# A change to a kernel

A Trainium2 kernel in Tile. Each change is traced through the code before it is run; then its result is given, and at the end why.

## The inputs

From the reference program:

~~~python
D_MODEL = 1024
BATCH = 1
SEQ = 1024
DEPTH = 1
D_CONV = D_MODEL // 2
D_POOL = D_MODEL // 2
D_SC = D_MODEL // 2
CONV_A_K = 31
SC_K = 3
POOL_WINDOWS = (2, 4, 8, 16)
N_POOL_GROUPS = len(POOL_WINDOWS)
POOL_GROUP_DIM = D_POOL // N_POOL_GROUPS
POOL_OUT_DIM = D_MODEL // N_POOL_GROUPS
MAX_WINDOW = max(POOL_WINDOWS)
N_BRANCH = 3
PROJ_SPLITS = (D_CONV, 2 * D_CONV, 2 * D_CONV + D_POOL, 2 * D_CONV + D_POOL + D_SC,
               2 * D_CONV + D_POOL + 2 * D_SC, 2 * D_CONV + D_POOL + 3 * D_SC)
D_IN_PROJ = 2 * D_CONV + D_POOL + 3 * D_SC + N_BRANCH * D_MODEL
N_MEM = 256
XATTN_HEADS = 4
XATTN_HEAD_DIM = D_MODEL // XATTN_HEADS
MOE_GROUPS = 4
EXPERTS_PER_GROUP = 4
N_EXPERTS = MOE_GROUPS * EXPERTS_PER_GROUP
EXPERT_TOP_K = 2
D_EXPERT = D_MODEL // 4
EPS = 1e-6
kernel_name = "hybrid_gated_conv_pool_shortconv_hiermoe"
~~~

The reference program's inputs, by name, type and shape:

~~~text
x: float32 [1, 1024, 1024]
mem: float32 [1, 256, 1024]
norm_mix_g: float32 [1, 1024]
w_in: float32 [1, 1024, 6144]
conv_a_w: float32 [1, 31, 512]
conv_a_b: float32 [1, 512]
ln_a_g: float32 [1, 512]
ln_a_b: float32 [1, 512]
w_a_out: float32 [1, 512, 1024]
w_pool_grp: float32 [1, 4, 128, 256]
pool_scale: float32 [1, 1024]
conv_c_w: float32 [1, 3, 512]
w_c_out: float32 [1, 512, 1024]
w_o: float32 [1, 1024, 1024]
norm_x_g: float32 [1, 1024]
norm_mem_g: float32 [1, 1024]
w_xq: float32 [1, 1024, 1024]
w_xkv: float32 [1, 1024, 2048]
w_xo: float32 [1, 1024, 1024]
norm_ffn_g: float32 [1, 1024]
w_rg: float32 [1, 1024, 4]
b_rg: float32 [1, 4]
w_re: float32 [1, 1024, 16]
b_re: float32 [1, 16]
w_e_gate: float32 [1, 16, 1024, 256]
w_e_up: float32 [1, 16, 1024, 256]
w_e_down: float32 [1, 16, 256, 1024]
norm_f_g: float32 [1024]
~~~

## The kernel

This version passes the check below. Parts that the changes do not touch are left out, as marked.

~~~python
from contextlib import ExitStack
import concourse.bass as bass
import concourse.tile as tile
from concourse import mybir
from concourse.bass import ds
from concourse.masks import make_identity
from concourse._compat import with_exitstack
F32 = mybir.dt.float32
F32R = mybir.dt.float32r
I32 = mybir.dt.int32
AF = mybir.ActivationFunctionType
OP = mybir.AluOpType
AX = mybir.AxisListType
PSUM = bass.MemoryType.PSUM
DRAM = bass.MemoryType.DRAM
P = 128
D = 1024
S = 1024
KD = D // P
NT = S // P
NMEM = 256
NH = 4
NE = 16
# ... lines 24 to 27 left out
BIG = 1e30
YBLK = NE * P
NBLK = S // P
CW = {}
_off = 0
for _n, _w in (("conv_w", 4 * TAPS), ("conv_b", 4), ("ln_g", 4), ("ln_b", 4), ("pool_s", 8),
               ("conv_c", 12), ("gx", 8), ("gf", 8), ("cinv", 64)):
# ... lines 35 to 37 left out
class Split:
    def __init__(self, hi, lo):
        self.hi = hi
        self.lo = lo
    def __getitem__(self, i):
        return Split(self.hi[i], self.lo[i])
def mm3(nc, outs, lhs, rhs, first, last):
    for o, r in zip(outs, rhs):
        nc.tensor.matmul(o, lhsT=lhs.hi, rhs=r.hi, start=first, stop=False)
    for o, r in zip(outs, rhs):
        nc.tensor.matmul(o, lhsT=lhs.hi, rhs=r.lo, start=False, stop=False)
    for o, r in zip(outs, rhs):
        nc.tensor.matmul(o, lhsT=lhs.lo, rhs=r.hi, start=False, stop=last)
class Stream:
    def __init__(self, nc, raw_pool, raw_tag, rings, items, queue):
        self.nc = nc
        self.raw_pool = raw_pool
# ... lines 55 to 60 stand in the diff
        self.got = {}
        self.n_dma = 0
        self.n_split = 0
    def load_to(self, n):
        n = min(n, len(self.items))
        while self.n_dma < n:
            i = self.n_dma
            src = self.items[i][0]
            r = self.raw_pool.tile([P, D], F32, tag=self.raw_tag, bufs=self.raw_bufs, name=f"raw{i}")
            r = r[:, :src.shape[1]]
            self.queue.dma_start(r, src)
            self.raw[i] = r
            self.n_dma += 1
    def split_to(self, n):
        n = min(n, len(self.items))
        self.load_to(n)
# ... lines 77 to 83 stand in the diff
            w = raw.shape[1]
            hi = hi[:, :w]
            lo = lo[:, :w]
            g = self.items[i][1]
            if g is None:
                nc.scalar.copy(hi, raw)
                nc.vector.tensor_tensor(lo, raw, hi.bitcast(F32), op=OP.subtract)
            else:
                nc.scalar.activation(hi, raw, AF.Copy, scale=g)
                nc.vector.scalar_tensor_tensor(lo, raw, g, hi.bitcast(F32), op0=OP.mult, op1=OP.subtract)
            self.got[i] = Split(hi, lo)
            self.n_split += 1
    def get(self, i):
        self.split_to(i + 1)
        return self.got[i]
@with_exitstack
def kernel_body(ctx: ExitStack, tc: tile.TileContext, x, mem, rows, cols, w_in, w_ac,
                             w_pool, w_o, w_qT, w_kv, w_xo, w_r, b_r, w_e, out, dump=None):
    nc = tc.nc
    ctx.enter_context(tc.manual_schedule())
    pe, act, dve, pool_e = nc.tensor, nc.scalar, nc.vector, nc.gpsimd
    dram = ctx.enter_context(tc.tile_pool(name="dram", bufs=1, space=DRAM))
    a_d = dram.tile([KD, P, D], F32, name="a_d")
# ... lines 107 to 112 stand in the diff
    sm = ctx.enter_context(tc.tile_pool(name="sm", bufs=2, space=PSUM))
    small = ctx.enter_context(tc.tile_pool(name="small", bufs=3))
    def acc_tile(name):
        t = acc.tile([P, D], F32, tag="acc", name=name)
        return t
    def halves(ap):
# ... lines 119 to 123 left out
    def col(name, i=0):
        c = CW[name] + i
        return colt[:, c:c + 1]
    def rstd_of(ss, name):
        v = small.tile([P, 1], F32, tag="v", name=f"v_{name}")
        l = small.tile([P, 1], F32, tag="l", name=f"l_{name}")
        y = small.tile([P, 1], F32, tag="y", name=f"y_{name}")
        q = small.tile([P, 1], F32, tag="q", name=f"q_{name}")
        r = small.tile([P, 1], F32, tag="r", name=f"r_{name}")
        dve.tensor_scalar(v, ss, 1.0 / D, EPS, op0=OP.mult, op1=OP.add)
        act.activation(y, v, AF.Sqrt)
        dve.reciprocal(y, y)
        dve.scalar_tensor_tensor(q, y, v, y, op0=OP.mult, op1=OP.mult)
        dve.tensor_scalar(q, q, -0.5, 1.5, op0=OP.mult, op1=OP.add)
        dve.tensor_tensor(r, q, y, op=OP.mult)
        return r
    def sumsq(src, junk, name):
        ss = small.tile([P, 1], F32, tag="ss", name=f"ss_{name}")
        act.activation(junk, src, AF.Square, accum_out=ss)
        return ss
    def transposes(src, name, n=8):
        ps = acc_tile(f"tr_{name}")
        for k in range(n):
            pe.transpose(ps[:, k * P:(k + 1) * P], src[:, k * P:(k + 1) * P], ident)
        return ps
    def split_into(dst, src):
        act.copy(dst.hi, src)
        dve.tensor_tensor(dst.lo, src, dst.hi.bitcast(F32), op=OP.subtract)
    def k8(ap):
        return ap.rearrange("p (k c) -> p k c", k=8)
    mix = ExitStack()
    hpool = mix.enter_context(tc.tile_pool(name="hpool", bufs=1, reuse_waits="tile"))
    hT = Split(hpool.tile([P, KD, S], F32R, name="hTh"), hpool.tile([P, KD, S], F32R, name="hTl"))
    wpool = mix.enter_context(tc.tile_pool(name="wpool", bufs=3, reuse_waits="tile"))
    pre = ExitStack()
    pp = pre.enter_context(tc.tile_pool(name="pp", bufs=1, reuse_waits="tile"))
    memT = Split(pp.tile([P, KD, NMEM], F32R, name="memTh"), pp.tile([P, KD, NMEM], F32R, name="memTl"))
    kT = Split(pp.tile([P, KD, NMEM], F32R, name="kTh"), pp.tile([P, KD, NMEM], F32R, name="kTl"))
    vT = Split(pp.tile([P, KD, NMEM], F32R, name="vTh"), pp.tile([P, KD, NMEM], F32R, name="vTl"))
    g_mem = pp.tile([P, D], F32, name="g_mem")
    g_mix = pp.tile([P, D], F32, name="g_mix")
    xr = {}
    def load_rows(key, src):
        t = pp.tile([P, D], F32, tag="xr", bufs=3, name=f"xr_{key}")
        xr[key] = t
        return t, src
    for i in range(2):
        t, s = load_rows(f"m{i}", mem[i * P:(i + 1) * P, :])
        nc.sync.dma_start(t, s)
    items = [(w_kv[i], None) for i in range(16)] + [(w_qT[i], None) for i in range(8)] \
# ... lines 174 to 184 stand in the diff
        xn = pp.tile([P, D], F32, tag="xn", bufs=2, name=f"xn_{key}")
        xn_of[key] = (xn, sumsq(xr[key], xn, key))
    def prep_scale(key, g):
        xn, ss = xn_of[key]
        dve.scalar_tensor_tensor(xn, xr[key], rstd_of(ss, key), g, op0=OP.mult, op1=OP.mult)
    def prep_tr(key):
        xn, _ = xn_of[key]
        xn_of[key] = transposes(xn, key)
    def prep_ev(key, dst):
        split_into(dst, k8(xn_of.pop(key)))
    def x_load(i):
        t, s = load_rows(i, x[i * P:(i + 1) * P, :])
        pool_e.dma_start(t, s)
# ... lines 198 to 201 left out
    st.split_to(1)
# ... lines 203 to 207 left out
    st.split_to(2)
    st.load_to(4)
    x_load(1)
    xparts = []
    for i in range(NT):
        def part0(i=i):
            if i + 2 < NT:
# ... lines 215 to 220 left out
    def xstep():
        if xparts:
            xparts.pop(0)()
    for c in range(16):
        st.load_to(c + 4)
        st.split_to(c + 3)
# ... lines 227 to 230 left out
        for k in range(KD):
            mm3(nc, [o], w[:, k * P:(k + 1) * P], [memT[:, k, :]], k == 0, k == KD - 1)
        xstep()
        if c % 4 == 3:
            dst = (kT if c < 8 else vT)[:, (c % 8) - 3:(c % 8) + 1, :]
            split_into(dst, ps.rearrange("p (f m) -> p f m", f=4))
    for h in range(NH):
        st.load_to(16 + 2 * h + 5)
        w = [st.get(16 + 2 * h), st.get(16 + 2 * h + 1)]
        st.split_to(16 + 2 * h + 3)
        for g in range(2):
            ps = acc_tile(f"A{h}_{g}")
# ... lines 243 to 246 left out
            ev = pp.tile([P, 4, NMEM], F32, tag="ev", bufs=2, name=f"Aev{h}_{g}")
            xstep()
            act.copy(ev, ps.rearrange("p (i m) -> p i m", i=4))
            nc.sync.dma_start(a_d[4 * g:4 * g + 4, :, h * NMEM:(h + 1) * NMEM].rearrange("i p m -> p i m"), ev)
            if g == 0:
                st.split_to(16 + 2 * h + 4)
    mst_items = []
    W_ITEM = {}
    def add_item(key, ap):
        W_ITEM[key] = len(mst_items)
        mst_items.append((ap, None))
# ... lines 258 to 280 left out
    for j in range(KD):
        h, mt = divmod(j, 2)
        w = [st.get(24 + 2 * h), st.get(24 + 2 * h + 1)]
        if mt == 0:
            st.load_to(24 + 2 * h + 5)
            st.split_to(24 + 2 * h + 3)
        else:
            st.split_to(24 + 2 * h + 4)
        if j == 6:
            mst.load_to(1)
        if j == 7:
            mst.load_to(2)
            mst.split_to(1)
        ps = acc_tile(f"VW{j}")
# ... lines 295 to 297 left out
        ev = pp.tile([P, D], F32, tag="ev", bufs=2, name=f"VWev{j}")
        xstep()
        act.copy(ev, ps)
        nc.sync.dma_start(vw_d[j], ev)
    while xparts:
        xstep()
    pre.close()
    if dump:
        dump("hTh", hT.hi.bitcast(F32))
        dump("hTl", hT.lo.bitcast(F32))
    mg_pool = ctx.enter_context(tc.tile_pool(name="mg", bufs=1, side="right", reuse_waits="tile"))
    merged = mg_pool.tile([P, KD, S], F32, name="merged")
    apool = ExitStack()
    ap_ = apool.enter_context(tc.tile_pool(name="convp", bufs=1, side="right", reuse_waits="tile"))
    mp = mix.enter_context(tc.tile_pool(name="mp", bufs=1, reuse_waits="tile"))
    def tmp_tile(name, w=D):
        t = mp.tile([P, D + PADP], F32, tag="tmp", bufs=4, name=name)
        return t[:, :w]
    fillers = []
    def fill(n):
        for _ in range(n):
            if fillers:
                fillers.pop(0)()
    conv = [ap_.tile([P, S], F32, name=f"conv{i}") for i in range(4)]
    def queue_conv(i, glu):
        def tap0():
            dve.tensor_scalar(conv[i], glu[:, 0:S], col("conv_w", i * TAPS), col("conv_b", i),
                              op0=OP.mult, op1=OP.add)
        fillers.append(tap0)
        for k in range(1, TAPS):
            fillers.append(lambda k=k: dve.scalar_tensor_tensor(
                conv[i], glu[:, k:k + S], col("conv_w", i * TAPS + k), conv[i], op0=OP.mult, op1=OP.add))
    steps = []
    def proj(key, ev, nfill):
        def mm():
            w = mst.get(W_ITEM[key])
            ps = acc_tile(f"ps_{key[1]}")
            for k in range(KD):
                mm3(nc, halves(ps), w[:, k * P:(k + 1) * P],
                    [hT[:, k, 0:512], hT[:, k, 512:1024]], k == 0, k == KD - 1)
            return ps
        steps.append((W_ITEM[key], mm, ev, nfill))
    sig = {}
    def ev_sig(key):
        def f(ps):
            t = tmp_tile(f"sig{key}")
# ... lines 344 to 346 left out
    def stage_a(i):
        proj(("in", T_AG + i), ev_sig(("a", i)), 5)
        def ev(ps):
            glu = ap_.tile([P, PADA + S], F32, tag="glu", bufs=2, name=f"glu{i}")
            pool_e.memset(glu[:, 0:PADA], 0.0)
            dve.tensor_tensor(glu[:, PADA:PADA + S], ps, sig.pop(("a", i)), op=OP.mult)
            queue_conv(i, glu)
        proj(("in", T_AV + i), ev, 5)
    def stage_p(g):
        w = 2 << g
        bh = mp.tile([P, S], F32R, tag="bh", bufs=4, name=f"ph{g}")
        bl = mp.tile([P, S], F32R, tag="bl", bufs=4, name=f"pl{g}")
        pooled = Split(bh, bl)
        def ev_u(ps):
            u = tmp_tile(f"u{g}", D + PADP)
            pool_e.memset(u[:, 0:PADP], 0.0)
# ... lines 363 to 366 left out
            while sh < w:
                nx = tmp_tile(f"s{g}_{sh}", D + PADP)
                dve.tensor_tensor(nx[:, lo + sh:], s[:, lo + sh:], s[:, lo:D + PADP - sh], op=OP.add)
# ... lines 370 to 372 left out
            r = tmp_tile(f"pool{g}")
            dve.scalar_tensor_tensor(r, s[:, PADP:], 1.0 / w, u[:, PADP:], op0=OP.mult, op1=OP.subtract)
            c0 = CW["cinv"] + g * 16
            dve.tensor_tensor(r[:, 0:16], s[:, PADP:PADP + 16], colt[:, c0:c0 + 16], op=OP.mult)
            dve.tensor_tensor(r[:, 0:16], r[:, 0:16], u[:, PADP:PADP + 16], op=OP.subtract)
# ... lines 378 to 381 left out
        for q in range(2):
# ... lines 383 to 388 left out
            def ev(ps, j=j):
                dve.scalar_tensor_tensor(merged[:, j, :], ps, col("pool_s", j), sig.pop(("p", j)),
                                         op0=OP.mult, op1=OP.mult)
            steps.append((W_ITEM[("pool", g)], mm, ev, 0))
    cbr = []
    def stage_c1(i):
        loc = {}
        def ev_x(ps):
            t = tmp_tile(f"cx{i}")
            act.copy(t, ps)
            loc["x"] = t
        def ev_c(ps):
            p = tmp_tile(f"cp{i}", 2 + S)
            pool_e.memset(p[:, 0:2], 0.0)
            dve.tensor_tensor(p[:, 2:2 + S], ps, loc["x"], op=OP.mult)
            c = tmp_tile(f"cc{i}")
# ... lines 405 to 411 left out
            b = Split(mp.tile([P, S], F32R, tag="bh", bufs=4, name=f"cbh{i}"),
                      mp.tile([P, S], F32R, tag="bl", bufs=4, name=f"cbl{i}"))
# ... lines 414 to 418 left out
    def stage_out(br, tg, j, bvec):
# ... lines 420 to 427 left out
        def ev(ps):
# ... lines 429 to 433 left out
    def ln_queue():
# ... lines 435 to 450 left out
        def f_sq(i):
            q = tmp_tile(f"lnsq{i}")
# ... lines 453 to 455 left out
            else:
                dve.tensor_tensor(loc["t"], loc["t"], q, op=OP.add)
        def f_rstd(h):
            var = loc["var", h]
            if h == 0:
                loc["y"] = tmp_tile("lny")
            y = loc["y"][:, h * 512:(h + 1) * 512]
            act.activation(y, var, AF.Sqrt, bias=epst)
            dve.reciprocal(y, y)
        def f_newton(h):
            var = loc["var", h]
            if h == 0:
                loc["q"] = tmp_tile("lnq")
            y = loc["y"][:, h * 512:(h + 1) * 512]
            q = loc["q"][:, h * 512:(h + 1) * 512]
            dve.scalar_tensor_tensor(q, var, EPS, y, op0=OP.add, op1=OP.mult)
            dve.tensor_tensor(q, q, y, op=OP.mult)
            dve.tensor_scalar(q, q, -0.5, 1.5, op0=OP.mult, op1=OP.add)
# ... lines 474 to 476 left out
        def f_silu():
            for i in range(4):
                act.activation(conv[i], conv[i], AF.Silu, scale=col("ln_g", i), bias=col("ln_b", i))
        fillers.append(f_sum)
        fillers.append(lambda: f_add(2))
        fillers.append(lambda: f_add(3))
        for h in range(2):
            fillers.append(lambda h=h: f_red(h, "mean"))
        for i in range(4):
            for h in range(2):
                fillers.append(lambda i=i, h=h: f_cen(i, h))
        for i in range(4):
            fillers.append(lambda i=i: f_sq(i))
        for h in range(2):
            fillers.append(lambda h=h: f_red(h, "var"))
        fillers.append(lambda: (f_rstd(0), f_rstd(1)))
        for h in range(2):
            fillers.append(lambda h=h: f_newton(h))
        for i in range(4):
            fillers.append(lambda i=i: f_z(i))
        fillers.append(f_silu)
# ... lines 498 to 509 left out
    def split_s():
        fill(len(fillers))
        for i in range(4):
            b = Split(mp.tile([P, S], F32R, tag="bh", bufs=4, name=f"sh{i}"),
                      mp.tile([P, S], F32R, tag="bl", bufs=4, name=f"sl{i}"))
            split_into(b, conv[i])
            sbr.append(b)
    a_items = [(w_o[k], None) for k in range(KD)] + [(a_d[k], col("gx", k)) for k in range(KD)] \
        + [(vw_d[k], None) for k in range(KD)] + [(w_e[e, q], None) for e in range(NE) for q in range(6)]
    for n, (wi, mm, ev, nf) in enumerate(steps):
# ... lines 520 to 522 left out
        if n == s_at + 1:
            split_s()
            apool.close()
            w0p = ctx.enter_context(tc.tile_pool(name="w0p", bufs=1, side="right", reuse_waits="tile"))
            ast = Stream(nc, wpool, "raw", [(w0p, "wh3", "wl3", 3)], a_items, nc.sync)
        if n in (s_at + 6, s_at + 9, s_at + 12):
            ast.split_to((n - s_at) // 3 - 1)
        ahead = max(s[0] for s in steps[:n + 3])
        mst.load_to(ahead + 2)
        mst.split_to(ahead + 1)
        ps = mm()
        fill(nf)
        ev(ps)
# ... lines 536 to 590 stand in the diff
    def act_split(name):
        return Split(atp.tile([P, KD, P], F32R, tag="ah", bufs=2, name=f"ah{name}"),
                     atp.tile([P, KD, P], F32R, tag="al", bufs=2, name=f"al{name}"))
    def slot(t):
        return merged[:, :, t * P:(t + 1) * P]
    live = {}
    def post_norm(ps, t, key):
        dve.tensor_tensor(x1[:, t, :], ps, x1[:, t, :], op=OP.add)
        xn = row_tile(f"xn{key}{t}")
        ss = sumsq(x1[:, t, :], xn, f"{key}{t}")
        return xn, rstd_of(ss, f"{key}{t}")
    def post_w(ps, t):
        xn, r = post_norm(ps, t, "w")
        dve.tensor_scalar(xn, x1[:, t, :], r, None, op0=OP.mult)
        live["w", t] = xn
    def tr_back(key, t):
        ps = transposes(live.pop((key, t)), f"{key}{t}")
        act.copy(slot(t), k8(ps))
    def post_s(ps, t):
        sc = 1.0 / 16.0
        mx = sml.tile([P, NH], F32, tag="mx", name=f"mx{t}")
        sums = sml.tile([P, NH], F32, tag="sums", name=f"sums{t}")
        pr = row_tile(f"pr{t}")
        dve.tensor_reduce(mx, ps.rearrange("p (h m) -> p h m", h=NH), axis=AX.X, op=OP.max)
        dve.tensor_scalar(mx, mx, -sc, None, op0=OP.mult)
        for h in range(NH):
            sl = slice(h * NMEM, (h + 1) * NMEM)
            act.activation(pr[:, sl], ps[:, sl], AF.Exp, scale=sc, bias=mx[:, h:h + 1],
                           accum_out=sums[:, h:h + 1])
        dve.reciprocal(sums, sums)
        for h in range(NH):
            sl = slice(h * NMEM, (h + 1) * NMEM)
            dve.tensor_scalar(pr[:, sl], pr[:, sl], sums[:, h:h + 1], None, op0=OP.mult)
        live["s", t] = pr
# ... lines 625 to 630 stand in the diff
        q = sml.tile([P, NE], F32, tag="fm", name=f"fm_{name}")
        qm = sml.tile([P, 1], F32, tag="fmm", name=f"fmm_{name}")
        dve.tensor_reduce(mx, vals, axis=AX.X, op=OP.max)
        dve.scalar_tensor_tensor(q[:, :n], vals, mx, desc[:, :n], op0=OP.is_equal, op1=OP.mult)
        dve.tensor_reduce(qm, q[:, :n], axis=AX.X, op=OP.max)
        dve.tensor_scalar(sel, q[:, :n], qm, None, op0=OP.is_equal)
    def v_tr(t):
        ps = transposes(x1[:, t, :], f"v{t}")
        tT = row_tile(f"tT{t}")
        act.copy(tT, ps)
        live["vt", t] = tT
    def v_logits(t):
        tT = live.pop(("vt", t))
        pr = sm.tile([P, 512], F32, tag="sm", name=f"rt{t}")
        for k in range(KD):
# ... lines 646 to 653 stand in the diff
        mlf = ml.rearrange("p g e -> p (g e)")
# ... lines 655 to 675 stand in the diff
            dve.tensor_scalar(si, s[:, t, :], rowid[:, k, t:t + 1], None, op0=OP.mult)
            ohs.append((oh, si))
        live["oh", t] = ohs
    def v_slots(t):
        ohs = live.pop(("oh", t))
        pi = sm.tile([P, 512], F32, tag="sm", name=f"pi{t}")
        for b in range(2):
            for k, (oh, si) in enumerate(ohs):
                pe.matmul(pi[:, b * NE:(b + 1) * NE], lhsT=oh[:, b * P:(b + 1) * P], rhs=si, start=k == 0, stop=k == 1)
        dve.tensor_tensor(idxf.rearrange("p b e -> p (b e)"), idxf.rearrange("p b e -> p (b e)"),
                          pi[:, 0:2 * NE], op=OP.add)
    posts = [post_w, post_s, post_v]
    mids = {}
    for t in range(NT):
        mids[t + 1, 1] = [lambda t=t: tr_back("w", t)]
        mids[8 + t + 1, 1] = [lambda t=t: tr_back("s", t)]
    for t in range(NT):
        g = 16 + t
        for key, f in (((g + 1, 0), v_tr), ((g + 1, 1), v_logits), ((g + 2, 0), v_rank), ((g + 2, 1), v_slots)):
            mids.setdefault(key, []).append(lambda t=t, f=f: f(t))
    def mid(g, h):
        for f in mids.get((g, h), []):
            f()
    splits = {}
    def act_split_of(g):
# ... lines 701 to 706 stand in the diff
        stage, t = divmod(g, 8)
        a = splits.pop(g)
        ps = acc_tile(f"at{g}")
        w = [ast.get(stage * 8 + k) for k in range(KD)]
        act_split_of(g + 1)
        for k in range(KD):
            mm3(nc, halves(ps), a[:, k, :], halves(w[k]), k == 0, k == KD - 1)
# ... lines 714 to 727 stand in the diff
    v_slots(6)
    v_rank(7)
# ... lines 730 to 765 stand in the diff
    def gather(e, b):
        dst = mslot("x")
# ... lines 768 to 773 stand in the diff
    def x_ev(ps, dst, h):
        split_into(dst[:, 4 * h:4 * h + 4, :], k8(ps)[:, 4 * h:4 * h + 4, :])
    def gate_up(xs, w, name):
        ps = sm.tile([P, 512], F32, tag="sm", name=f"gu{name}")
        for k in range(KD):
            c0 = (k % 2) * 512
# ... lines 780 to 786 stand in the diff
    def act_tr0(sg, name):
        ps = sm.tile([P, 512], F32, tag="sm", name=f"at{name}")
        for f in range(2):
# ... lines 790 to 797 stand in the diff
        for f in range(2):
            mm3(nc, [ps[:, h * 512:(h + 1) * 512]], aT[:, f * P:(f + 1) * P],
                [w[4 + f][:, h * 512:(h + 1) * 512]], f == 0, f == 1)
    def y_out(ps, rows_i):
        ys = mslot("y")
# ... lines 803 to 811 stand in the diff
        dve.tensor_reduce(gv, e4, axis=AX.X, op=OP.add)
        dve.tensor_tensor(m2, m2, m1, op=OP.subtract)
# ... lines 814 to 866 stand in the diff
            pa1 = act_tr0(sg1, f"b{e}")
            down(yps, aT, w, 1)
            aT1 = act_tr1(pa1, f"b{e}")
            yp1 = acc_tile(f"yb{e}")
            down(yp1, aT1, w, 0)
            down(yp1, aT1, w, 1)
            y_out(yp1, rowi[:, 1, e:e + 1])
        with cmp.Else():
# ... lines 875 to 907 stand in the diff
    v = {n: np.asarray(a) for n, a in inputs.items()}
    def col_tiles(w, k):
        return w.reshape(k, P, w.shape[1] // P, P).transpose(2, 1, 0, 3).reshape(-1, P, k * P)
    def chan(w, n):
        return w.reshape(n, P).T
    def taps(w):
# ... lines 914 to 921 left out
    a["rows"] = np.stack([v["norm_mem_g"][0], v["norm_mix_g"][0], v["norm_ffn_g"][0], v["norm_f_g"]])
    a["cols"] = np.concatenate([
        taps(v["conv_a_w"][0]), chan(v["conv_a_b"][0], 4), chan(v["ln_a_g"][0], 4), chan(v["ln_a_b"][0], 4),
        chan(v["pool_scale"][0], 8), taps(v["conv_c_w"][0]), chan(v["norm_x_g"][0], 8), chan(v["norm_ffn_g"][0], 8),
        np.broadcast_to(cinv.reshape(1, 64), (P, 64))], axis=1)
    a["w_in"] = col_tiles(v["w_in"][0], KD)
    a["w_ac"] = np.stack([col_tiles(v[n][0], 4).reshape(4, 2, P, 512).transpose(0, 2, 1, 3).reshape(4, P, D)
                          for n in ("w_a_out", "w_c_out")])
    a["w_pool"] = v["w_pool_grp"][0]
    a["w_o"] = v["w_o"][0].reshape(KD, P, D)
    a["w_qT"] = v["w_xq"][0].T.reshape(KD, P, D)
    a["w_kv"] = col_tiles(v["w_xkv"][0], KD)
    a["w_xo"] = v["w_xo"][0].reshape(KD, P, D)
    a["w_r"] = np.concatenate([v["w_rg"][0], v["w_re"][0]], axis=1).reshape(KD, P, 20).transpose(1, 0, 2)
    a["b_r"] = np.concatenate([v["b_rg"], v["b_re"]], axis=1)
    gu = np.stack([v["w_e_gate"][0], v["w_e_up"][0]], axis=2).reshape(NE, 4, 2, P, 512)
    gu = gu.transpose(0, 1, 3, 2, 4).reshape(NE, 4, P, D)
    a["w_e"] = np.concatenate([gu, v["w_e_down"][0].reshape(NE, 2, P, D)], axis=1)
    return {n: np.ascontiguousarray(a[n]) for n in _ARGS}
def kernel(**inputs):
# ... lines 942 to 946 left out
    for name, a in _layout(inputs).items():
        arrays[f"in_{name}_dram"] = a
        args.append(nc.dram_tensor(f"in_{name}_dram", a.shape, mybir.dt.from_np(a.dtype), kind="ExternalInput").ap())
    args.append(nc.dram_tensor("out_0_dram", (S, D), F32, kind="ExternalOutput").ap())
# ... lines 951 to 953 left out
    return np.asarray(r.results[0]["out_0_dram"]).reshape(1, S, D)
~~~

## The check

Each version is built for the chip and then run in the instruction-level simulator with its race detector on. The run must end, and the outputs must be finite and agree with the reference within bounds. A version can fail by a data race, a semaphore race, a deadlock, NaN or inf, wrong values, a read of memory that it has not written, or a refusal by the build. The simulator fills memory that was never written with NaN and refuses most reads of bytes that still belong to an earlier tile. Tile gives a tile its slot at its first write; tiles of one tag take their slots in the order in which the code first writes them, while other ready work may be reordered; a deadlock over slots is found when the kernel is built.

## Change 1, to the kernel above

~~~diff
--- before.py
+++ after.py
@@ -55,6 +55,7 @@
         self.raw_tag = raw_tag
         self.raw_bufs = 3
         self.rings = rings
+        self.rings_of = lambda i: self.rings[i % len(self.rings)]
         self.items = items
         self.queue = queue
         self.raw = {}
@@ -77,7 +78,7 @@
         nc = self.nc
         while self.n_split < n:
             i = self.n_split
-            pool, th, tl, nb = self.rings[i % len(self.rings)]
+            pool, th, tl, nb = self.rings_of(i)
             hi = pool.tile([P, D], F32R, tag=th, bufs=nb, name=f"wh{i}")
             lo = pool.tile([P, D], F32R, tag=tl, bufs=nb, name=f"wl{i}")
             raw = self.raw.pop(i)
@@ -107,6 +108,8 @@
     vw_d = dram.tile([KD, P, D], F32, name="vw_d")
     t_d = dram.tile([S, D], F32, name="t_d")
     y_d = dram.tile([2 * S + P, D], F32, name="y_d")
+    x2_d = dram.tile([S, D], F32, name="x2_d")
+    tab_d = dram.tile([S, 4], F32, name="tab_d")
     idx_d = dram.tile([NE * (NBLK - 2), P], I32, name="idx_d")
     const = ctx.enter_context(tc.tile_pool(name="const", bufs=1))
     acc = ctx.enter_context(tc.tile_pool(name="acc", bufs=3, space=PSUM))
@@ -174,11 +177,16 @@
         + [(w_xo[i], None) for i in range(8)]
     st = Stream(nc, wpool, "raw", [(wpool, "wh", "wl", 3), (pp, "w2h", "w2l", 2)], items, nc.sync)
     make_identity(nc, ident)
+    zt = pp.tile([P, D], F32, tag="ev", bufs=2, name="zt")
+    pool_e.memset(zt, 0.0)
     pool_e.dma_start(g_mem, rows[0:1, :].to_broadcast([P, D]))
     pool_e.dma_start(g_mix, rows[1:2, :].to_broadcast([P, D]))
     pool_e.dma_start(colt, cols)
     dve.memset(onesm, 1.0 / 512)
     dve.memset(epst, EPS)
+    def clear_y(n0, n1):
+        for n in range(n0, n1):
+            pool_e.dma_start(y_d[n * P:(n + 1) * P, :], zt)
     st.load_to(2)
     xn_of = {}
     def prep_square(key):
@@ -536,55 +544,70 @@
     if dump:
         dump("merged", merged)
     mix.close()
-    xpool = ctx.enter_context(tc.tile_pool(name="xpool", bufs=1, reuse_waits="tile"))
+    rp = ctx.enter_context(tc.tile_pool(name="rp", bufs=1, reuse_waits="tile"))
+    att = ExitStack()
+    xpool = att.enter_context(tc.tile_pool(name="xpool", bufs=1, reuse_waits="tile"))
     x1 = xpool.tile([P, NT, D], F32, name="x1")
-    grow = xpool.tile([P, D], F32, tag="grow", name="grow")
+    sml = att.enter_context(tc.tile_pool(name="sml", bufs=2, reuse_waits="tile"))
+    atp = att.enter_context(tc.tile_pool(name="atp", bufs=1, reuse_waits="tile"))
+    ringp = ctx.enter_context(tc.tile_pool(name="ringp", bufs=1, side="right", reuse_waits="tile"))
+    NB = 7
+    ring_a = (w0p, "wh3", "wl3", 3)
+    ring_b = (ringp, "wh7", "wl7", NB)
+    EW = 24
+    late_rings = [ring_b] * NB + [ring_a] * 3
+    def rings_of(i):
+        if i < EW:
+            return ring_a if i % 10 < 3 else ring_b
+        return late_rings[min((i - EW) % 12, 10)]
+    ast.rings_of = rings_of
+    ast.raw_pool = ringp
+    ast.raw_tag = "raw2"
+    ast.raw_bufs = 4
+    grow = xpool.tile([P, D], F32, name="grow")
     w_rt = xpool.tile([P, KD, 20], F32, name="w_rt")
     b_rt = xpool.tile([P, 20], F32, name="b_rt")
-    rp = ctx.enter_context(tc.tile_pool(name="rp", bufs=1, reuse_waits="tile"))
-    ringp = ctx.enter_context(tc.tile_pool(name="ringp", bufs=1, side="right", reuse_waits="tile"))
-    sml = ctx.enter_context(tc.tile_pool(name="sml", bufs=2, reuse_waits="tile"))
-    atp = ctx.enter_context(tc.tile_pool(name="atp", bufs=1, reuse_waits="tile"))
-    ast.rings = [ast.rings[0]] * 3 + [(ringp, "wh7", "wl7", 6)] * 6
-    ast.raw_pool = ringp
-    ast.raw_tag = "raw2"
-    ast.raw_bufs = 3
-    for t in range(NT):
-        pool_e.dma_start(x1[:, t, :], x[t * P:(t + 1) * P, :])
-    pool_e.dma_start(grow, rows[2:3, :].to_broadcast([P, D]))
-    pool_e.dma_start(w_rt, w_r)
-    pool_e.dma_start(b_rt, b_r.to_broadcast([P, 20]))
-    for k in range(KD):
-        dve.tensor_scalar(w_rt[:, k, :], w_rt[:, k, :], col("gf", k), None, op0=OP.mult)
-    iota256 = rp.tile([P, 256], F32, name="iota256")
-    pool_e.iota(iota256, pattern=[[1, 256]], base=0, channel_multiplier=0, allow_small_or_imprecise_dtypes=True)
-    desc = rp.tile([P, NE], F32, name="desc")
-    pool_e.iota(desc, pattern=[[-1, NE]], base=NE, channel_multiplier=0, allow_small_or_imprecise_dtypes=True)
+    iota256 = xpool.tile([P, 256], F32, name="iota256")
+    desc = xpool.tile([P, NE], F32, name="desc")
+    tri = xpool.tile([P, P], F32, name="tri")
     rowid = rp.tile([P, 2, NT], F32, name="rowid")
-    pool_e.iota(rowid, pattern=[[S, 2], [P, NT]], base=1, channel_multiplier=1, allow_small_or_imprecise_dtypes=True)
     dumpid = rp.tile([P, 1], F32, name="dumpid")
-    pool_e.iota(dumpid, pattern=[[0, 1]], base=2 * S + 1, channel_multiplier=1, allow_small_or_imprecise_dtypes=True)
-    tri = rp.tile([P, P], F32, name="tri")
-    pool_e.iota(tri, pattern=[[1, P]], base=0, channel_multiplier=-1, allow_small_or_imprecise_dtypes=True)
-    dve.tensor_scalar(tri, tri, 0.0, None, op0=OP.is_gt)
     ones = rp.tile([P, P], F32, name="ones")
-    dve.memset(ones, 1.0)
     lg = rp.tile([P, NT, 20], F32, name="lg")
     s1 = rp.tile([P, NT, NE], F32, name="s1")
     s2 = rp.tile([P, NT, NE], F32, name="s2")
-    rank = rp.tile([P, NT, NE], F32, name="rank")
+    gs = rp.tile([P, NT, 4], F32, name="gs")
+    rank = rp.tile([P, NT, 20], F32, name="rank")
     gm = rp.tile([P, NT], F32, name="gm")
     m1 = rp.tile([P, NT], F32, name="m1")
     m2 = rp.tile([P, NT], F32, name="m2")
     r12 = rp.tile([P, 2, NT], F32, name="r12")
-    msum = rp.tile([P, NE], F32, name="msum")
-    dve.memset(msum, 0.0)
+    msum = rp.tile([P, 20], F32, name="msum")
     idxf = rp.tile([P, 2, NE], F32, name="idxf")
-    dve.memset(idxf, 0.0)
     rowi = rp.tile([P, 2, NE], I32, name="rowi")
     toki = rp.tile([P, 2, NE], I32, name="toki")
-    cnt = rp.tile([P, NE], F32, name="cnt")
-    cnti = rp.tile([P, NE + 1], I32, name="cnti")
+    cnti = rp.tile([P, 20], I32, name="cnti")
+    cntf = rp.tile([P, 20], F32, name="cntf")
+    def x_again(t):
+        if t < NT:
+            pool_e.dma_start(x1[:, t, :], x[t * P:(t + 1) * P, :])
+    def routing_loads():
+        pool_e.dma_start(grow, rows[2:3, :].to_broadcast([P, D]))
+        pool_e.dma_start(w_rt, w_r)
+        pool_e.dma_start(b_rt, b_r.to_broadcast([P, 20]))
+        small_int = dict(allow_small_or_imprecise_dtypes=True)
+        pool_e.iota(iota256, pattern=[[1, 256]], base=0, channel_multiplier=0, **small_int)
+        pool_e.iota(desc, pattern=[[-1, NE]], base=NE, channel_multiplier=0, **small_int)
+        pool_e.iota(rowid, pattern=[[S, 2], [P, NT]], base=1, channel_multiplier=1, **small_int)
+        pool_e.iota(dumpid, pattern=[[0, 1]], base=2 * S + 1, channel_multiplier=1, **small_int)
+        pool_e.iota(tri, pattern=[[1, P]], base=0, channel_multiplier=-1, **small_int)
+    def routing_consts():
+        for k in range(KD):
+            dve.tensor_scalar(w_rt[:, k, :], w_rt[:, k, :], col("gf", k), None, op0=OP.mult)
+        dve.tensor_scalar(tri, tri, 0.0, None, op0=OP.is_gt)
+        dve.memset(ones, 1.0)
+        dve.memset(msum, 0.0)
+        dve.memset(idxf, 0.0)
     def row_tile(name):
         t = atp.tile([P, D], F32, tag="xn", bufs=3, name=name)
         return t
@@ -625,6 +648,7 @@
     def post_v(ps, t):
         xn, r = post_norm(ps, t, "v")
         dve.scalar_tensor_tensor(xn, x1[:, t, :], r, grow, op0=OP.mult, op1=OP.mult)
+        pool_e.dma_start(x2_d[t * P:(t + 1) * P, :], x1[:, t, :])
         pool_e.dma_start(t_d[t * P:(t + 1) * P, :], xn)
         live["v", t] = r
     def first_max(vals, n, sel, mx, name):
@@ -646,8 +670,8 @@
             pe.matmul(pr[:, 0:20], lhsT=tT[:, k * P:(k + 1) * P], rhs=w_rt[:, k, :], start=k == 0, stop=k == KD - 1)
         dve.scalar_tensor_tensor(lg[:, t, :], pr[:, 0:20], live.pop(("v", t)), b_rt, op0=OP.mult, op1=OP.add)
         gsel = sml.tile([P, 4], F32, tag="gsel", name=f"gsel{t}")
-        first_max(lg[:, t, 0:4], 4, gsel, gm[:, t:t + 1], f"g{t}")
-        dve.tensor_scalar(gsel, gsel, -1.0, BIG, op0=OP.add, op1=OP.mult)
+        first_max(lg[:, t, 0:4], 4, gs[:, t, :], gm[:, t:t + 1], f"g{t}")
+        dve.tensor_scalar(gsel, gs[:, t, :], -1.0, BIG, op0=OP.add, op1=OP.mult)
         ml = sml.tile([P, 4, 4], F32, tag="ml", name=f"ml{t}")
         dve.tensor_tensor(ml, lg[:, t, 4:20].rearrange("p (g e) -> p g e", g=4),
                           gsel[:, :, None].to_broadcast([P, 4, 4]), op=OP.add)
@@ -655,21 +679,22 @@
         first_max(mlf, NE, s1[:, t, :], m1[:, t:t + 1], f"a{t}")
         dve.scalar_tensor_tensor(mlf, s1[:, t, :], -2.0 * BIG, mlf, op0=OP.mult, op1=OP.add)
         first_max(mlf, NE, s2[:, t, :], m2[:, t:t + 1], f"b{t}")
-        both = sml.tile([P, NE], F32, tag="both", name=f"both{t}")
-        dve.tensor_tensor(both, s1[:, t, :], s2[:, t, :], op=OP.add)
+        both = sml.tile([P, 20], F32, tag="both", name=f"both{t}")
+        dve.tensor_tensor(both[:, 0:NE], s1[:, t, :], s2[:, t, :], op=OP.add)
+        dve.tensor_copy(both[:, NE:20], gs[:, t, :])
         live["both", t] = both
     def v_rank(t):
         both = live.pop(("both", t))
         prk = sm.tile([P, 512], F32, tag="sm", name=f"rk{t}")
-        pe.matmul(prk[:, 0:NE], lhsT=ones, rhs=msum, start=True, stop=False)
-        pe.matmul(prk[:, 0:NE], lhsT=tri, rhs=both, start=False, stop=True)
-        dve.tensor_copy(rank[:, t, :], prk[:, 0:NE])
+        pe.matmul(prk[:, 0:20], lhsT=ones, rhs=msum, start=True, stop=False)
+        pe.matmul(prk[:, 0:20], lhsT=tri, rhs=both, start=False, stop=True)
+        dve.tensor_copy(rank[:, t, :], prk[:, 0:20])
         dve.tensor_tensor(msum, msum, both, op=OP.add)
         junk = sml.tile([P, NE], F32, tag="junk", name=f"junk{t}")
         ohs = []
         for k, s in ((0, s1), (1, s2)):
             r = r12[:, k, t:t + 1]
-            dve.scalar_tensor_tensor(junk, s[:, t, :], 1.0, rank[:, t, :], op0=OP.mult, op1=OP.mult, accum_out=r)
+            dve.scalar_tensor_tensor(junk, s[:, t, :], 1.0, rank[:, t, 0:NE], op0=OP.mult, op1=OP.mult, accum_out=r)
             oh = atp.tile([P, 256], F32, tag="oh", bufs=2, name=f"oh{k}_{t}")
             dve.tensor_scalar(oh, iota256, r, None, op0=OP.is_equal)
             si = sml.tile([P, NE], F32, tag=f"si{k}", name=f"si{k}_{t}")
@@ -701,6 +726,8 @@
         if g < 24:
             splits[g] = act_split(f"g{g}")
             split_into(splits[g], slot(g % 8))
+    x_again(0)
+    x_again(1)
     act_split_of(0)
     ast.split_to(8)
     for g in range(24):
@@ -714,14 +741,17 @@
             if k == 3:
                 mid(g, 0)
         mid(g, 1)
+        x_again(g + 2)
+        if g == 8:
+            routing_loads()
+        if g == 10:
+            routing_consts()
         if t == 0:
-            ast.split_to(stage * 8 + 9)
-            ast.load_to(stage * 8 + 12)
+            ast.split_to(stage * 8 + 10)
+            ast.load_to(stage * 8 + 14)
         if t == 7:
             ast.split_to(stage * 8 + 16)
         posts[stage](ps, t)
-        if dump and g == 7:
-            dump("x1", x1)
     v_tr(7)
     v_rank(6)
     v_logits(7)
@@ -730,36 +760,32 @@
     v_slots(7)
     if dump:
         dump("x2", x1)
+    att.close()
+    ET = mybir.EngineType
+    CALC = [ET.PE, ET.Activation, ET.DVE]
+    CALC_P = CALC + [ET.Pool]
+    mo = ctx.enter_context(tc.tile_pool(name="mo", bufs=1, reuse_waits="tile"))
+    ring_c = (mo, "wh2", "wl2", 12 - 3 - NB)
+    late_rings.append(ring_c)
     def slot_rows(src, rows_i, toks_i, n, name):
-        e = sml.tile([P, n], F32, tag="se", bufs=1, name=f"se{name}")
-        g = sml.tile([P, n], F32, tag="sg2", bufs=1, name=f"sg{name}")
+        e = mo.tile([P, n], F32, tag="se", name=f"se{name}")
+        g = mo.tile([P, n], F32, tag="sg2", name=f"sg{name}")
         dve.tensor_scalar(e, src, 0.0, dumpid, op0=OP.is_equal, op1=OP.mult)
         dve.scalar_tensor_tensor(e, src, -1.0, e, op0=OP.add, op1=OP.add)
-        dve.tensor_copy(rows_i, e)
         dve.tensor_scalar(g, e, float(S), -float(S), op0=OP.is_ge, op1=OP.mult)
         dve.tensor_tensor(g, g, e, op=OP.add)
+        dve.tensor_copy(rows_i, e)
         dve.tensor_scalar(e, g, float(S), None, op0=OP.is_lt)
-        dve.tensor_tensor(g, g, e, op=OP.mult)
-        dve.tensor_copy(toks_i, g)
+        dve.tensor_tensor(toks_i, g, e, op=OP.mult)
     def flat(ap):
         return ap.rearrange("p b e -> p (b e)")
     slot_rows(flat(idxf), flat(rowi), flat(toki), 2 * NE, "m")
     pc = sm.tile([P, 512], F32, tag="sm", name="pc")
-    pe.matmul(pc[:, 0:NE], lhsT=ones, rhs=msum, start=True, stop=True)
-    dve.tensor_copy(cnti[:, 0:NE], pc[:, 0:NE])
-    cmax = sml.tile([P, 1], F32, tag="cmax", name="cmax")
-    dve.tensor_reduce(cmax, pc[:, 0:NE], axis=AX.X, op=OP.max)
-    dve.tensor_copy(cnti[:, NE:NE + 1], cmax)
-    pool_e.dma_start(grow, rows[3:4, :].to_broadcast([P, D]))
-    if dump:
-        dump("rowi", rowi)
-        dump("cnti", cnti)
-        dump("rank", rank)
-        dump("s1", s1)
-        dump("s2", s2)
-    mslots = {"x": 0, "y": 0}
+    pe.matmul(pc[:, 0:20], lhsT=ones, rhs=msum, start=True, stop=True)
+    mslots = {"x": 0, "y": 0, "f": 0}
     def mslot(kind):
-        i = mslots[kind] % 4 + (0 if kind == "x" else 4)
+        n, base = {"x": (3, 0), "y": (2, 3), "f": (3, 5)}[kind]
+        i = mslots[kind] % n + base
         mslots[kind] += 1
         return merged[:, i, :]
     xg = {}
@@ -768,6 +794,14 @@
         pool_e.indirect_dma_start(out=dst, out_offset=None, in_=t_d[:, :],
                                   in_offset=bass.IndirectOffsetOnAxis(ap=toki[:, b, e:e + 1], axis=0))
         xg[e, b] = dst
+    def count_of(e, engines):
+        return nc.values_load(cnti[0:1, e:e + 1], engines=engines, min_val=0, max_val=S)
+    gather(0, 0)
+    dve.tensor_copy(cntf, pc[:, 0:20])
+    dve.tensor_copy(cnti, cntf)
+    def xs_tile(name):
+        return Split(mo.tile([P, KD, P], F32R, tag="xh", bufs=3, name=f"xh{name}"),
+                     mo.tile([P, KD, P], F32R, tag="xl", bufs=3, name=f"xl{name}"))
     def x_tr(src, ps, ks):
         for k in ks:
             pe.transpose(ps[:, k * P:(k + 1) * P], src[:, k * P:(k + 1) * P], ident)
@@ -780,7 +814,7 @@
             mm3(nc, [ps], xs[:, k, :], [w[k // 2][:, c0:c0 + 512]], k == 0, k == KD - 1)
         return ps
     def act_of(ps, name):
-        sg = atp.tile([P, 256], F32, tag="sg", bufs=2, name=f"sg{name}")
+        sg = mo.tile([P, 256], F32, tag="sg", bufs=2, name=f"sg{name}")
         act.activation(sg, ps[:, 0:256], AF.Silu)
         dve.tensor_tensor(sg, sg, ps[:, 256:512], op=OP.mult)
         return sg
@@ -790,8 +824,8 @@
             pe.transpose(ps[:, f * P:(f + 1) * P], sg[:, f * P:(f + 1) * P], ident)
         return ps
     def act_tr1(ps, name):
-        aT = Split(atp.tile([P, 2 * P], F32R, tag="aTh", bufs=2, name=f"aTh{name}"),
-                   atp.tile([P, 2 * P], F32R, tag="aTl", bufs=2, name=f"aTl{name}"))
+        aT = Split(mo.tile([P, 2 * P], F32R, tag="aTh", bufs=2, name=f"aTh{name}"),
+                   mo.tile([P, 2 * P], F32R, tag="aTl", bufs=2, name=f"aTl{name}"))
         split_into(aT, ps[:, 0:2 * P])
         return aT
     def down(ps, aT, w, h):
@@ -803,9 +837,31 @@
         act.copy(ys, ps)
         pool_e.indirect_dma_start(out=y_d[:, :], out_offset=bass.IndirectOffsetOnAxis(ap=rows_i, axis=0),
                                   in_=ys, in_offset=None)
-    EW = 24
-    def late_weights():
-        e4 = sml.tile([P, NT, 4], F32, tag="e4", bufs=1, name="e4")
+    grow2 = mo.tile([P, D], F32, name="grow2")
+    tab = mo.tile([P, NT, 4], F32, name="tab")
+    stab = mo.tile([P, NT, 4], F32, name="stab")
+    posf = mo.tile([P, NT], F32, name="posf")
+    posi = mo.tile([P, NT], I32, name="posi")
+    cum = mo.tile([P, 5], F32, name="cum")
+    flagf = mo.tile([P, 4, NT], F32, name="flagf")
+    flagi = mo.tile([P, 4, NT], I32, name="flagi")
+    e4 = mo.tile([P, NT, 4], F32, name="e4")
+    gv = mo.tile([P, NT], F32, name="gv")
+    def order_a():
+        pool_e.dma_start(grow2, rows[3:4, :].to_broadcast([P, D]))
+        dve.memset(cum[:, 0:1], 0.0)
+        for g in range(4):
+            dve.tensor_tensor(cum[:, g + 1:g + 2], cum[:, g:g + 1], cntf[:, NE + g:NE + g + 1], op=OP.add)
+        dve.tensor_tensor(e4, rank[:, :, NE:20], cum[:, None, 0:4].to_broadcast([P, NT, 4]), op=OP.add)
+        dve.tensor_tensor(e4, e4, gs, op=OP.mult)
+        dve.tensor_reduce(posf, e4, axis=AX.X, op=OP.add)
+        dve.tensor_copy(posi, posf)
+        for g in range(4):
+            dve.tensor_scalar(flagf[:, g, :], rowid[:, 0, :], cum[:, g + 1:g + 2], None, op0=OP.is_le)
+    def order_b():
+        for g in range(3, 0, -1):
+            dve.tensor_tensor(flagf[:, g, :], flagf[:, g, :], flagf[:, g - 1, :], op=OP.subtract)
+        dve.tensor_copy(flagi, flagf)
         for t in range(NT):
             dve.tensor_scalar(e4[:, t, :], lg[:, t, 0:4], gm[:, t:t + 1], None, op0=OP.subtract)
         act.activation(e4, e4, AF.Exp)
@@ -814,53 +870,88 @@
         act.activation(m2, m2, AF.Exp)
         dve.tensor_scalar(m1, m2, 1.0, None, op0=OP.add)
         dve.tensor_tensor(gv, gv, m1, op=OP.mult)
-        dve.reciprocal(wts[:, 0, :], gv)
-        dve.tensor_tensor(wts[:, 1, :], wts[:, 0, :], m2, op=OP.mult)
-    gv = rp.tile([P, NT], F32, name="gv")
-    wts = rp.tile([P, 2, NT], F32, name="wts")
-    ET = mybir.EngineType
-    gate_eng = [ET.PE, ET.Activation, ET.DVE]
-    def count_of(e, engines):
-        return nc.values_load(cnti[0:1, e:e + 1], engines=engines, min_val=0, max_val=S)
-    gather(0, 0)
+        dve.reciprocal(gv, gv)
+        dve.tensor_copy(tab[:, :, 2], gv)
+        dve.tensor_tensor(tab[:, :, 3], gv, m2, op=OP.mult)
+        dve.tensor_scalar(tab[:, :, 0:2].bitcast(I32), rowid.rearrange("p k t -> p t k"), -1.0, None, op0=OP.add)
+        for t in range(NT):
+            pool_e.indirect_dma_start(out=tab_d[:, :],
+                                      out_offset=bass.IndirectOffsetOnAxis(ap=posi[:, t:t + 1], axis=0),
+                                      in_=tab[:, t, :], in_offset=None)
+        pool_e.dma_start(stab, tab_d.rearrange("(q p) c -> p q c", p=P))
+    fin = {}
+    def flag_of(g, q, engines):
+        return nc.values_load(flagi[0:1, g, q:q + 1], engines=engines, min_val=0, max_val=1)
+    def fin_gather(g, q):
+        n = fin.setdefault("n", 0)
+        fin["n"] += 1
+        if n % 2:
+            bufs = [mo.tile([P, D], F32, tag=f"fb{i}", name=f"fb{i}_{g}_{q}") for i in range(3)]
+        else:
+            bufs = [mslot("f") for i in range(3)]
+        with tc.If(flag_of(g, q, [ET.Pool]) > 0):
+            for dst, src, c in ((bufs[0], x2_d, 0), (bufs[1], y_d, 0), (bufs[2], y_d, 1)):
+                pool_e.indirect_dma_start(
+                    out=dst, out_offset=None, in_=src[:, :],
+                    in_offset=bass.IndirectOffsetOnAxis(ap=stab[:, q, c:c + 1].bitcast(I32), axis=0))
+        fin[g, q] = bufs
+    def fin_combine(g, q):
+        xq, y1, y2 = fin.pop((g, q))
+        with tc.If(flag_of(g, q, [ET.Activation, ET.DVE, ET.Pool]) > 0):
+            dve.scalar_tensor_tensor(xq, y1, stab[:, q, 2:3], xq, op0=OP.mult, op1=OP.add)
+            dve.scalar_tensor_tensor(xq, y2, stab[:, q, 3:4], xq, op0=OP.mult, op1=OP.add)
+            ss = sumsq(xq, y1, f"f{g}_{q}")
+            dve.scalar_tensor_tensor(y2, xq, rstd_of(ss, f"f{g}_{q}"), grow2, op0=OP.mult, op1=OP.mult)
+            pool_e.indirect_dma_start(out=out[:, :], out_offset=bass.IndirectOffsetOnAxis(
+                ap=stab[:, q, 0:1].bitcast(I32), axis=0), in_=y2, in_offset=None)
+    def fin_tasks(g):
+        todo = [lambda: fin_gather(g, 0)]
+        for q in range(NT):
+            if q + 1 < NT:
+                todo.append(lambda q=q: fin_gather(g, q + 1))
+            todo.append(lambda q=q: fin_combine(g, q))
+        return todo
     with tc.If(count_of(0, [ET.Pool]) > P):
         gather(0, 1)
-    xs0 = act_split("e0")
+    xs0 = xs_tile("0")
     ps = acc_tile("xe0")
     for h in range(2):
         x_tr(xg[0, 0], ps, range(4 * h, 4 * h + 4))
         x_ev(ps, xs0, h)
+    side = [order_a, order_b]
     for e in range(NE):
         w = [ast.get(EW + 6 * e + q) for q in range(6)]
         if e + 1 < NE:
             gather(e + 1, 0)
-        xs1 = Split(atp.tile([P, KD, P], F32R, tag="bh", bufs=1, name=f"bh{e}"),
-                    atp.tile([P, KD, P], F32R, tag="bl", bufs=1, name=f"bl{e}"))
-        with tc.If(count_of(e, gate_eng) > P):
+        xs1 = xs_tile(f"b{e}")
+        with tc.If(count_of(e, CALC) > P):
             xp1 = acc_tile(f"xb{e}")
             for h in range(2):
                 x_tr(xg[e, 1], xp1, range(4 * h, 4 * h + 4))
                 x_ev(xp1, xs1, h)
         gu = gate_up(xs0, w, f"{e}")
+        ast.split_to(EW + 6 * e + 9)
         sg = act_of(gu, f"{e}")
         if e + 1 < NE:
             with tc.If(count_of(e + 1, [ET.Pool]) > P):
                 gather(e + 1, 1)
             xps = acc_tile(f"xe{e + 1}")
-            xs0 = act_split(f"e{e + 1}")
+            xs0 = xs_tile(f"{e + 1}")
             x_tr(xg[e + 1, 0], xps, range(4))
             x_ev(xps, xs0, 0)
-        ps = act_tr0(sg, f"{e}")
+        pa = act_tr0(sg, f"{e}")
         if e + 1 < NE:
             x_tr(xg[e + 1, 0], xps, range(4, 8))
-        aT = act_tr1(ps, f"{e}")
+        aT = act_tr1(pa, f"{e}")
         if e + 1 < NE:
             x_ev(xps, xs0, 1)
-        if e == 0:
-            late_weights()
-        ast.split_to(EW + 6 * e + 9)
+        ast.split_to(EW + 6 * e + 12)
+        ast.load_to(EW + 6 * e + 18)
+        for _ in range(4 if e > 1 else 1):
+            if side:
+                side.pop(0)()
         yps = acc_tile(f"y{e}")
-        with tc.If(count_of(e, gate_eng + [ET.Pool]) > P) as cmp:
+        with tc.If(count_of(e, CALC_P) > P) as cmp:
             gu1 = gate_up(xs1, w, f"b{e}")
             sg1 = act_of(gu1, f"b{e}")
             down(yps, aT, w, 0)
@@ -875,33 +966,10 @@
             down(yps, aT, w, 0)
             down(yps, aT, w, 1)
         y_out(yps, rowi[:, 0, e:e + 1])
-        ast.split_to(EW + 6 * e + 12)
-        ast.load_to(EW + 6 * e + 15)
-    ys = {}
-    def y_load(t):
-        for k in range(2):
-            yt = mslot("xy"[k])
-            nc.sync.dma_start(yt, y_d[k * S + t * P:k * S + (t + 1) * P, :])
-            ys[t, k] = yt
-    outs = {}
-    def fin_a(t):
-        for k in range(2):
-            dve.scalar_tensor_tensor(x1[:, t, :], ys[t, k], wts[:, k, t:t + 1], x1[:, t, :], op0=OP.mult, op1=OP.add)
-        if t + 4 < NT:
-            y_load(t + 4)
-        xn = row_tile(f"o{t}")
-        outs[t] = (xn, sumsq(x1[:, t, :], xn, f"o{t}"))
-    def fin_b(t):
-        xn, ss = outs[t]
-        dve.scalar_tensor_tensor(xn, x1[:, t, :], rstd_of(ss, f"o{t}"), grow, op0=OP.mult, op1=OP.mult)
-        act.dma_start(out[t * P:(t + 1) * P, :], xn)
-    for t in range(4):
-        y_load(t)
-    for t in range(NT):
-        fin_a(t)
-        if t:
-            fin_b(t - 1)
-    fin_b(NT - 1)
+        if e % 4 == 3:
+            side += fin_tasks(e // 4)
+    while side:
+        side.pop(0)()
 _ARGS = ["x", "mem", "rows", "cols", "w_in", "w_ac", "w_pool", "w_o", "w_qT", "w_kv", "w_xo", "w_r", "b_r", "w_e"]
 def _layout(inputs):
     import numpy as np
~~~

### Trace

1. Hunks in order.
- Stream: adds `rings_of`, and `split_to` uses it.
- DRAM: adds `x2_d` [1024,1024] and `tab_d` [1024,4].
- Setup: adds `zt` (tag "ev", zeroed by Pool) and the function `clear_y`.
- Attention set-up: pools regrouped under `att`; ring_b has 7 slots, raw2 has 4; x reloads and routing constants move into functions.
- Routing: `gs`, 20-wide `rank`/`msum`/`both`; `x1` is also stored to `x2_d`.
- Attention loop: new prefetch depths and new call sites.
- Tail: `att.close()`, pool `mo`, ring_c with 2 slots, merged slots 3 x / 2 y / 3 f.
- Ordering: `order_a`/`order_b` build positions, flags and `tab_d`; `fin_gather`/`fin_combine` replace the y_load/fin_a/fin_b tail.
- Expert loop: side tasks, and prefetch to +12 split, +18 loaded.

2. Rings. Items 0-2 use ring_a and 3-9 ring_b. At g=0, `split_to(10)` fills the seventh ring_b slot. `load_to(14)` leaves raws 10-13, exactly 4. At g=7, items 10-12 reuse the slots of 0-2 and 13-15 those of 3-5, after the last stage-0 matmuls. Items 24 and 25 reuse the slots of 14 and 15, finished with stage 1. Item 30 reuses item 23's slot after g=23. Items 34 and 35 give index 10, appended by `late_rings.append(ring_c)` before they are split. At e=1, items 36-41 take the slots of 24-29, whose expert is done. No ring slot is demanded early.

3. Raw slots in the expert loop. At e=0, `split_to(36)` then `load_to(42)` leaves six raws, 36-41, for `raw_bufs = 4`. Does raw40 block? It waits for raw36's split, which comes in e=1's `split_to(39)`. Sync carries only this stream there, and raw36 is loaded already, so the engines themselves have no cycle: Activation and Vector reach the split without raw40. The load does stand before several `tc.If` blocks, and whether the builder can leave it pending across them is not established by the printed lines. This remains a deadlock risk, not a finding.

4. Space in the attention phase, bytes per partition. Right side: merged 32768, w0p 24576, ring_b 57344, raw2 16384, total 131072. `xpool` is about 39200, `atp` 12288+16384+2048 = 30720, `sml` about 1100, `rp` about 3900. Constants and `small` add roughly 2800. The total is about 208800 against about 208 KiB. It fits. Pool `mo` (24K+16K+12K+4K+4K+2K and small tiles) is below what `att` gives back.

5. Early readers. `x_again(0)` and `x_again(1)` precede the loop; each g issues tile g+2, ahead of `post_w`'s read. `routing_loads` at g=8 and `routing_consts` at g=10 precede `v_tr` at group 17, and `grow` is first read at g=16. `gs` is written by `first_max` before `gsel` reads it. Each has its writer.

6. Expert buffers. `xh` has 3 slots: at e=0 they hold "0", "b0" and "1". "b1" takes "0"'s slot after `gate_up(xs0...)`; "2" takes b0's after the If. The x slots run 0,1,2,0: gather(1,1) overwrites (0,0), whose transposes are already issued and tracked. The f slots alternate with the fb tiles, and gather q+2 follows combine q. These hold.

7. Position table. `posf` is the group's `rank` plus `cum[g]`, masked by `gs`: a permutation of 0..1023 in group order. So `tab_d` is fully written before `stab` loads it. Columns 0 and 1 are integer `rowid - 1`, i.e. token n and n+1024, the rows `y_out` scatters to. The indices are in bounds.

8. Which group finishes a block? `rowid` has base 1 and channel multiplier 1, so partition 0 of block q holds 128q+1. `order_a` sets the flag by `is_le` against `cum[g+1]`, and `order_b` subtracts group g-1's. `flag_of` reads `flagi[0:1, g, q:q+1]`, partition 0. The flag therefore names the group of the block's first position, and each block is flagged once.

9. Numbers. Suppose group 0 has 250 tokens. Block 1 covers positions 128-255; its first is in group 0, and positions 250-255 belong to group 1. After e=3, `side += fin_tasks(0)`. At e=4 four tasks run: gather 0, gather 1, combine 0, gather 2. They come before e=4's `y_out`. So gather 1 fetches `y_d` rows of six tokens whose experts are among 4-7. Both choices of a token lie in its own group, because `ml` gets -BIG for the others, so neither row is written.

10. Does something fill `y_d` first? `clear_y` would write zeros from `zt`, but no line of the diff calls it, and unchanged lines cannot name a new function. The rows hold the simulator's NaN. Tile's dependency on `y_d` orders this gather after earlier scatters only; the later ones come after it.

11. Propagation. `fin_combine(0, 1)` multiplies y1 by `stab[:, q, 2:3]` and adds it to xq: NaN on six partitions. Then `sumsq`, `rstd_of` and y2 are NaN, and the scatter puts those rows into `out`. No later group is flagged for the block, so nothing rewrites them. Only if every group boundary fell on a multiple of 128 would this vanish. A middle boundary (group 1/2) behaves alike at e=8 to 11 unless its block is gathered after all the needed experts. Group 3's blocks are finished after e=15 and are safe.

12. Weighing. Straddling blocks read unwritten `y_d`, which follows for ordinary group counts on every schedule. The six-over-four raw prefetch is a possible earlier stop at build, undecided. The never-written read shows itself as NaN carried by the gather into Vector arithmetic and the output. The forecast is a failure by NaN.

Verdict before the run: it produces NaN or inf (chance of passing: 5 in 100).

### Result

The version produced NaN or inf.

~~~text
NonfiniteError: y_d_62 has 25600 nan elements, 19.53125% of the runs that the gather moves
~~~

## Trying a fix

Step 8 found it: the flag goes to the group of a block's first position. The 25600 NaN elements of `y_d_62` are 25 rows of 1024, and 25/128 is 19.53125%. The flag must name the last position's group; calling `clear_y` would only turn NaN into wrong zeros.

~~~diff
--- before.py
+++ after.py
@@ -858,5 +858,6 @@
         dve.tensor_copy(posi, posf)
         for g in range(4):
-            dve.tensor_scalar(flagf[:, g, :], rowid[:, 0, :], cum[:, g + 1:g + 2], None, op0=OP.is_le)
+            dve.tensor_scalar(flagf[:, g, :], rowid[:, 0, :], float(P - 1), cum[:, g + 1:g + 2],
+                              op0=OP.add, op1=OP.is_le)
     def order_b():
         for g in range(3, 0, -1):
~~~

Partition 0 now compares 128q+128 with `cum[g+1]`, so a block is gathered only once every group it touches has been scattered. The differences stay 0 or 1, and block 7 meets 1024 <= 1024 for group 3, so each block is finished once. No tile or slot is added. An immediate followed by a per-partition scalar already stands in `slot_rows`. What remains is a fault in the combine or final scatter that the stop at the gather hid. Chance of passing: 87 in 100.

The patched version passed the check.

The patched version passed: the message at the gather is gone, no fault appeared behind it, and the results agree with the reference. It was not run on a chip. The patch cures the fault, since a block now waits for the group of its last position. It gives up only the early finish of straddling blocks. `clear_y` is still never called, so the zeros in `zt` are never read, and the run shows that the check passes without clearing `y_d`.

## Why change 1 failed

Rule, from the code: a block may be gathered only when every row that it names has been scattered. As the flag is raised once per block and each group's tasks are queued when its experts are done, it has to name the last group that the block touches.

The earlier kernel was protected because `y_load` ran after the whole expert loop.

A chip would be harmed too: the tokens past the boundary whose rows were not yet scattered would be combined from whatever `y_d` held, with no second pass over the block (from the code, not run).

The trace in hindsight. The forecast was right, for the right cause. Steps 8 to 10 decided it: the flag on the first position, the gather before the later scatters, and the uncalled `clear_y`. Step 9's six rows were an example; the run had 25. The "Only if" of step 11 is too strong, because a straddling block gathered late, after the experts of all its tokens, would be clean too. Step 3 left open whether six raws over four slots deadlock; the patched version keeps those lines and passes, which settles it for this program. Step 11's path on through `sumsq` to `out`, which step 12 repeats, was not shown: the failing run stopped at the gather.

To carry over. When a final pass is moved up beside its producers and gated by a per-block flag, check that the flag waits for the producer of every element that the block names. Where the blocks lie in the order in which the producers finish, as here, that is the producer of the last element, not of the first.
